# A change to a kernel

A Trainium2 kernel in Tile. Each change is traced through the code before it is run; then its result is given, and at the end why.

## The inputs

From the reference program:

~~~python
D_MODEL = 2048
BATCH = 1
SEQ = 1024
DEPTH = 1
DEC_BATCH = 1
DEC_SEQ = 32
PAST_LEN = 256
CHUNK = 64
Q_BLOCK = 128
D_MIX = D_MODEL
DA_WIDTH = D_MIX // 2
DA_HEADS = 8
DA_V_DIM = DA_WIDTH // DA_HEADS
DA_QK_DIM = DA_V_DIM // 2
RW_WIDTH = D_MIX - DA_WIDTH
RW_HEAD = 64
RW_HEADS = RW_WIDTH // RW_HEAD
RW_LORA_W = 64
RW_LORA_A = 64
ROPE_THETA = 10000.0
NORM_EPS = 1e-6
LNX_EPS = 64e-5
RW_SHIFT_COLS = 3 * RW_WIDTH + RW_LORA_W + RW_LORA_A
IN_COLS = 4 * DA_WIDTH + RW_SHIFT_COLS + RW_WIDTH
NEG_INF = -1e30
kernel_name = "hymba_diffattn_rwkv7_stream_step"
_first_inputs = setup_inputs
_narrow_inputs = setup_inputs
~~~

The reference program's inputs, by name, type and shape:

~~~text
x_prompt: float32 [1, 1024, 2048]
x_sample: float32 [1, 32, 2048]
cache_attn_k: float32 [1, 1, 256, 8, 2, 64]
cache_attn_v: float32 [1, 1, 256, 8, 128]
state_rwkv_wkv: float32 [1, 1, 16, 64, 64]
state_rwkv_shift: float32 [1, 1, 1, 3200]
norm_g: float32 [1, 2048]
w_in: float32 [1, 2048, 8320]
q_norm_g: float32 [1, 64]
k_norm_g: float32 [1, 64]
lambda_q1: float32 [1, 64]
lambda_k1: float32 [1, 64]
lambda_q2: float32 [1, 64]
lambda_k2: float32 [1, 64]
subln_g: float32 [1, 128]
shift_mu: float32 [1, 3200]
w0: float32 [1, 1024]
w_up: float32 [1, 64, 1024]
a0: float32 [1, 1024]
a_up: float32 [1, 64, 1024]
k_k: float32 [1, 1024]
k_a: float32 [1, 1024]
r_k: float32 [1, 16, 64]
lnx_g: float32 [1, 1024]
lnx_b: float32 [1, 1024]
w_out: float32 [1, 2048, 2048]
~~~

## The kernel

This version passes the check below.

~~~python
import math
from contextlib import ExitStack
import numpy as np
import concourse.bacc as bacc
import concourse.bass as bass
import concourse.tile as tile
from concourse import mybir
from concourse.bass_utils import run_bass_kernel_spmd
F32 = mybir.dt.float32
F32R = mybir.dt.float32r
AF = mybir.ActivationFunctionType
ALU = mybir.AluOpType
AX = mybir.AxisListType
PSUM = bass.MemoryType.PSUM
DRAM = bass.MemoryType.DRAM
D = 2048
SEQ = 1024
DEC = 32
PAST = 256
KT = D // 128
NH = 8
NP = 8
L = 64
EPS = 1e-6
LNX_EPS = 64e-5
KAPPA = math.exp(-0.5)
LAM_INIT = 0.8 - 0.6 * math.exp(-0.3 * 0)
SCALE = 64 ** -0.5
NEG = -1e30
NA = 544
NB = 512
XORD_A = list(range(256)) + list(range(1024, 1056)) + list(range(256, 512))
C_ID, C_BLK, C_MASK, C_ST, C_END = 0, 128, 256, 384, 416
P_NG, P_QG, P_KG, P_SUB, P_MU, P_W0, P_A0, P_KK, P_KA, P_RK, P_LG, P_LB, P_SH, P_END = (
    0, 16, 17, 18, 19, 44, 52, 60, 68, 76, 84, 92, 100, 125)
def build(tc, I, O):
    nc = tc.nc
    V, S, G, PE = nc.vector, nc.scalar, nc.gpsimd, nc.tensor
    ctx = ExitStack()
    sb = ctx.enter_context(tc.tile_pool(name="sb", bufs=1))
    ps = ctx.enter_context(tc.tile_pool(name="ps", bufs=1, space=PSUM))
    dr = ctx.enter_context(tc.tile_pool(name="dr", bufs=1, space=DRAM))
    cnt = [0]
    def T(shape, tag, dt=F32, bufs=1):
        cnt[0] += 1
        return sb.tile(shape, dt, tag=tag, name=f"{tag}_{cnt[0]}", bufs=bufs)
    def PT(tag, bufs, shape=(128, 512)):
        cnt[0] += 1
        return ps.tile(list(shape), F32, tag=tag, name=f"{tag}_{cnt[0]}", bufs=bufs)
    def am():
        return PT("am", 1)
    rwb = [0]
    def rm():
        rwb[0] += 1
        return PT(("ch", "Y")[rwb[0] % 2], 1)
    def dma(out, in_):
        nc.sync.dma_start(out, in_)
    def gmul(out, a, b):
        G.tensor_tensor(out, a, b, op=ALU.mult)
    S.preload_act_table_set("natural_log_exp_and_others")
    cst = T([128, C_END], "cst")
    dma(cst, I["consts"])
    par = T([128, P_END], "par")
    dma(par, I["params"])
    ident = cst[:, C_ID:C_ID + 128]
    blk = cst[:, C_BLK:C_BLK + 128]
    mask = cst[:, C_MASK:C_MASK + 128]
    idst = cst[0:64, C_ST:C_ST + 32]
    ones = T([128, 128], "ones")
    V.memset(ones, 1.0)
    cvec = T([128, 4], "cvec")
    V.memset(cvec[:, 0:1], EPS)
    V.memset(cvec[:, 1:2], LNX_EPS)
    V.memset(cvec[:, 2:3], 1.0)
    V.memset(cvec[:, 3:4], 0.0)
    b_eps, b_lnx, b_one = cvec[:, 0:1], cvec[:, 1:2], cvec[:, 2:3]
    neg = T([128, 16], "neg")
    V.tensor_scalar(neg, par[:, P_W0:P_W0 + 16], -1.0, None, ALU.mult)
    subg = T([128, 1], "subg")
    V.tensor_scalar(subg, par[:, P_SUB:P_SUB + 1], 1.0 - LAM_INIT, None, ALU.mult)
    def col(base, i=0):
        return par[:, base + i:base + i + 1]
    lamv = T([128, 4, 64], "t", bufs=4)
    dma(lamv, I["lam"])
    lp = T([128, 2, 64], "t", bufs=4)
    V.tensor_tensor(lp, lamv[:, 0:4:2, :], lamv[:, 1:4:2, :], op=ALU.mult)
    ls = T([128, 2], "ls")
    V.tensor_reduce(ls, lp, AX.X, ALU.add)
    S.activation(ls, ls, AF.Exp)
    neglam = T([128, 1], "neglam")
    V.tensor_tensor(neglam, ls[:, 1:2], ls[:, 0:1], op=ALU.subtract)
    V.tensor_scalar(neglam, neglam, -LAM_INIT, None, ALU.add)
    lamcol = T([64, 1], "lamcol")
    V.memset(lamcol[0:32], 1.0)
    V.tensor_copy(lamcol[32:64], neglam[32:64])
    rstd = T([128, 4], "rstd")
    def stats_b():
        for i in range(4, 8):
            ss = T([128, 2], "ss", bufs=2)
            for j in range(2):
                xt = T([128, 1024], f"E{j}")
                dma(xt, I["x_prompt"][i * 128:(i + 1) * 128, j * 1024:(j + 1) * 1024])
                S.activation(xt, xt, AF.Square, accum_out=ss[:, j:j + 1])
            V.tensor_tensor(rstd[:, i - 4:i - 3], ss[:, 0:1], ss[:, 1:2], op=ALU.add)
        S.activation(rstd, rstd, AF.Ln, bias=b_eps, scale=1.0 / D)
        S.activation(rstd, rstd, AF.Exp, scale=-0.5)
    Sbd = T([128, NP, 2, 64], "Sbd")
    G.memset(Sbd, 0.0)
    prevs = T([128, 25], "prevs")
    G.memset(prevs, 0.0)
    shout = T([128, 2, 25], "shout")
    mixd = [dr.tile([16, 128, n], F32, name=f"mixd{i}") for i, n in enumerate((NA, NB))]
    kpast = dr.tile([NH, 128, 512], F32, name="kpast")
    vpast = dr.tile([NH, 128, 512], F32, name="vpast")
    XH = [None] * KT
    XL = [None] * KT
    def split_x(k, src):
        n = src.shape[-1]
        XH[k] = T([128, n], f"xh{k}", F32R)
        XL[k] = T([128, n], f"xl{k}", F32R)
        S.copy(XH[k], src)
        V.tensor_tensor(XL[k], src, XH[k].bitcast(F32), op=ALU.subtract)
    def prep_a():
        n = NA
        raw = []
        acc = T([128, n], "asg")
        for k, tag in enumerate(["kT", "Vt", "E0", "E1", "aT", "AR", "BKUV", "ms", "ts", "rk", "ca", "MM",
                                 "kk", "P3", "bo", "d"]):
            xr = T([128, n], tag)
            dma(xr, I["xA"][:, k, :])
            raw.append(xr)
            if k == 0:
                S.activation(acc, xr, AF.Square)
            else:
                s2 = T([128, n], "t", bufs=4)
                S.activation(s2, xr, AF.Square)
                V.tensor_tensor(acc, acc, s2, op=ALU.add)
        rb = T([128, n], "q")
        for (c0, m) in ((0, 272), (272, 272)):
            p = am()
            PE.matmul(p[:, :m], ones, acc[:, c0:c0 + m], start=True, stop=True)
            S.activation(rb[:, c0:c0 + m], p[:, :m], AF.Ln, bias=b_eps, scale=1.0 / D)
            S.activation(rb[:, c0:c0 + m], rb[:, c0:c0 + m], AF.Exp, scale=-0.5)
        for k, xr in enumerate(raw):
            V.scalar_tensor_tensor(xr, xr, col(P_NG, k), rb, ALU.mult, ALU.mult)
            split_x(k, xr)
    def prep_b():
        n = NB
        rb = T([128, n], "q")
        for j in range(4):
            dg = T([128, 128], "os", bufs=2)
            V.tensor_scalar(dg, ident, rstd[:, j:j + 1], None, ALU.mult)
            p = am()
            PE.matmul(p[:, :128], ones, dg, start=True, stop=True)
            S.copy(rb[:, 128 * j:128 * j + 128], p[:, :128])
        for k in range(KT):
            xr = T([128, n], "t", bufs=4)
            dma(xr, I["xB"][:, k, :])
            V.scalar_tensor_tensor(xr, xr, col(P_NG, k), rb, ALU.mult, ALU.mult)
            split_x(k, xr)
    wcnt = [0]
    def proj(wsrc, chunks):
        banks = [PT("pj", 3) for _ in chunks]
        ws = []
        hp = tc.high_priority()
        hp.__enter__()
        for g in range(4):
            raw = T([128, 4, 128], "wr", bufs=2)
            dma(raw, wsrc[:, g * 512:(g + 1) * 512].rearrange("p (k f) -> p k f", k=4))
            wh = T([128, 4, 128], "wh", F32R, bufs=3)
            wl = T([128, 4, 128], "wl", F32R, bufs=3)
            S.copy(wh, raw)
            wcnt[0] += 1
            if wcnt[0] % 3 == 0:
                G.tensor_tensor(wl, raw, wh.bitcast(F32), op=ALU.subtract)
            else:
                V.tensor_tensor(wl, raw, wh.bitcast(F32), op=ALU.subtract)
            ws.append((wh, wl))
        hp.__exit__(None, None, None)
        for g, (wh, wl) in enumerate(ws):
            for b, (c0, n) in enumerate(chunks):
                for k in range(4 * g, 4 * g + 4):
                    for m, (w, x) in enumerate(((wh, XH), (wh, XL), (wl, XH))):
                        PE.matmul(banks[b][:, :n], w[:, k % 4, :], x[k][:, c0:c0 + n],
                                  start=(k == 0 and m == 0), stop=(k == KT - 1 and m == 2))
        return [(banks[b], c0, n) for b, (c0, n) in enumerate(chunks)]
    def rsqrt(t, src, scale, bias):
        S.activation(t, src, AF.Ln, bias=bias, scale=scale)
        S.activation(t, t, AF.Exp, scale=-0.5)
    def silu(out, banks):
        for (p, c0, n) in banks:
            S.activation(out[:, c0:c0 + n], p[:, :n], AF.Exp, scale=-1.0)
            S.activation(out[:, c0:c0 + n], out[:, c0:c0 + n], AF.Ln, bias=b_one)
            S.activation(out[:, c0:c0 + n], out[:, c0:c0 + n], AF.Exp, scale=-1.0)
            V.tensor_tensor(out[:, c0:c0 + n], p[:, :n], out[:, c0:c0 + n], op=ALU.mult)
    def halves(n):
        return [(0, n)] if n <= 512 else [(0, n // 2), (n // 2, n - n // 2)]
    def att_unit_proj(half, h):
        n = (NA, NB)[half]
        chunks = [(0, 288), (288, 256)] if half == 0 else [(0, 512)]
        cosT, sinT = ropes[half]
        st = {}
        def qk(which, dst):
            banks = proj(I["w_in"][which * 8 + h], chunks)
            t1 = T([128, n], "t", bufs=4)
            t2 = T([128, n], "t", bufs=4)
            for (p, c0, m) in banks:
                S.activation(t1[:, c0:c0 + m], p[:, :m], AF.Identity,
                             scale=col(P_QG if which == 0 else P_KG))
                S.activation(t2[:, c0:c0 + m], p[:, :m], AF.Square)
            t3 = T([128, n], "t", bufs=4)
            for q in range(4):
                dma(t3[32 * q:32 * q + 32], t1[32 * (q ^ 1):32 * (q ^ 1) + 32])
            for (c0, m) in halves(n):
                pn = am()
                PE.matmul(pn[:, :m], blk, t2[:, c0:c0 + m], start=True, stop=True)
                rsqrt(t2[:, c0:c0 + m], pn[:, :m], 1.0 / 64, b_eps)
            gmul(t1, t1, cosT)
            V.tensor_tensor(t3, t3, sinT, op=ALU.mult)
            V.tensor_tensor(t1, t1, t3, op=ALU.add)
            V.tensor_tensor(dst, t1, t2, op=ALU.mult)
        q = T([128, n], "q")
        qk(0, q)
        kT = T([128, 1024], "kT")
        k0 = 0 if half == 0 else 512
        qk(1, kT[:, k0:k0 + n])
        Vt = T([128, 8, 128], "Vt")
        if half == 0:
            dma(O["kA"][h], kT[:, 0:n])
            dma(kpast[h].rearrange("p (a b) -> p a b", a=2),
                kT[:, 0:576].rearrange("p (a b) -> p a b", a=2)[:, :, 0:256])
        else:
            dma(O["kB"][h], kT[:, 512:1024])
            dma(kT[:, 0:512], kpast[h])
            dma(Vt[:, 0:4, :], vpast[h].rearrange("p (a b) -> p a b", a=4))
        banks = proj(I["w_in"][16 + h], chunks)
        vT = T([128, n], "t", bufs=4)
        for (p, c0, m) in banks:
            S.copy(vT[:, c0:c0 + m], p[:, :m])
        dma(O["vA" if half == 0 else "vB"][h], vT)
        offs = [0, 128, 288, 416] if half == 0 else [0, 128, 256, 384]
        b0 = 0 if half == 0 else 4
        pt = am()
        for j in range(4):
            PE.transpose(pt[:, 128 * j:128 * j + 128], vT[:, offs[j]:offs[j] + 128], ident)
        S.copy(Vt[:, b0:b0 + 4, :], pt.rearrange("p (a b) -> p a b", a=4))
        if half == 0:
            dma(vpast[h].rearrange("p (a b) -> p a b", a=4), Vt[:, 0:4, :])
            pt = am()
            PE.transpose(pt[0:32, 0:128], vT[:, 256:288], ident)
            S.copy(Vt[0:32, 4, :], pt[0:32, 0:128])
        banks = proj(I["w_in"][24 + h], chunks)
        sg = T([128, n], "asg")
        silu(sg, banks)
        return dict(q=q, kT=kT, Vt=Vt, sg=sg, offs=offs)
    def att_finish(o_ps, m, il, sg, c0):
        oj = T([128, 128], "os", bufs=2)
        sm = T([128, 2], "sm", bufs=4)
        S.activation(oj[:m], o_ps, AF.Square, scale=il, accum_out=sm[:m, 0:1])
        rsqrt(sm[:m, 1:2], sm[:m, 0:1], 1.0 / 128, b_eps[:m])
        if not isinstance(il, float):
            V.tensor_tensor(sm[:m, 1:2], sm[:m, 1:2], il, op=ALU.mult)
        os_ = T([128, 128], "os", bufs=2)
        V.tensor_scalar(os_[:m], o_ps, sm[:m, 1:2], None, ALU.mult)
        pt = am()
        PE.transpose(pt[:, 0:m], os_[:m], ident[:m, :m])
        V.scalar_tensor_tensor(sg[:, c0:c0 + m], pt[:, 0:m], subg, sg[:, c0:c0 + m],
                               ALU.mult, ALU.mult)
    def att_unit_down(half, h, st):
        q, kT, Vt, sg, offs = st["q"], st["kT"], st["Vt"], st["sg"], st["offs"]
        for j in range(4):
            qt = j + 4 * half
            nk = (qt + 1) * 128
            qc = offs[j]
            if half == 0:
                segs = [(0, 0, min(nk, 256))] + ([(256, 288, nk - 256)] if nk > 256 else [])
            else:
                segs = [(0, 0, 512), (512, 512, nk - 512)]
            E = [T([128, 1024], "E0"), T([128, 1024], "E1")]
            mx = T([128, 2], "sm", bufs=4)
            l = T([128, 4], "l", bufs=2)
            if half == 0:
                sc = PT("sc", 1, (128, 2, 512))
                scs = [sc[:, 0, :], sc[:, 1, :]]
                for c in range(2):
                    for (d0, s0, m) in segs:
                        PE.matmul(scs[c][:, d0:d0 + m], q[64 * c:64 * c + 64, qc:qc + 128],
                                  kT[64 * c:64 * c + 64, s0:s0 + m], start=True, stop=True)
                V.memset(sc[0:64, :, nk - 64:nk], NEG)
                V.tensor_reduce(mx, sc[:, :, :nk], AX.X, ALU.max)
                V.tensor_scalar(mx, mx, -SCALE, None, ALU.mult)
                for c in range(2):
                    S.activation(E[c][:, :nk], scs[c][:, :nk], AF.Exp, bias=mx[:, c:c + 1],
                                 scale=SCALE, accum_out=l[:, c:c + 1])
            else:
                for c in range(2):
                    sc = PT("sc", 1, (128, 2, 512)).rearrange("p a b -> p (a b)")
                    for (d0, s0, m) in segs:
                        PE.matmul(sc[:, d0:d0 + m], q[64 * c:64 * c + 64, qc:qc + 128],
                                  kT[64 * c:64 * c + 64, s0:s0 + m], start=True, stop=True)
                    V.memset(sc[0:64, nk - 64:nk], NEG)
                    V.tensor_reduce(mx[:, c:c + 1], sc[:, :nk], AX.X, ALU.max)
                    V.tensor_scalar(mx[:, c:c + 1], mx[:, c:c + 1], -SCALE, None, ALU.mult)
                    S.activation(E[c][:, :nk], sc[:, :nk], AF.Exp, bias=mx[:, c:c + 1],
                                 scale=SCALE, accum_out=l[:, c:c + 1])
            V.reciprocal(l[:, 2:4], l[:, 0:2])
            V.scalar_tensor_tensor(l[:, 1:2], l[:, 0:1], neglam, l[:, 3:4], ALU.mult, ALU.mult)
            V.scalar_tensor_tensor(E[0][:, :nk], E[1][:, :nk], l[:, 1:2], E[0][:, :nk],
                                   ALU.mult, ALU.add)
            nb = qt + 1
            aT = T([128, 8, 128], "aT")
            pt = PT("sc", 1, (128, 8, 128))
            for kb in range(nb):
                PE.transpose(pt[:, kb, :], E[0][:, 128 * kb:128 * kb + 128], ident)
            S.copy(aT[:, 0:min(nb, 4), :], pt[:, 0:min(nb, 4), :])
            if nb > 4:
                V.tensor_copy(aT[:, 4:nb, :], pt[:, 4:nb, :])
            po = am()
            for kb in range(nb):
                PE.matmul(po[:, :128], aT[:, kb, :], Vt[:, kb, :], start=(kb == 0), stop=(kb == nb - 1))
            att_finish(po[:, :128], 128, l[:, 2:3], sg, qc)
        if half == 0:
            ck = T([128, 256], "ck")
            dma(ck, I["ckT"][h])
            cv = T([128, 2, 128], "cv")
            dma(cv, I["cv"][:, h, :].rearrange("(j p) d -> p j d", p=128))
            qb = T([128, 64], "qb")
            G.memset(qb, 0.0)
            for c in range(2):
                G.tensor_copy(qb[64 * c:64 * c + 64, 32 * c:32 * c + 32],
                              q[64 * c:64 * c + 64, 256:288])
            p = am()
            PE.matmul(p[0:64, 0:256], qb, ck, start=True, stop=True)
            PE.matmul(p[0:64, 256:288], qb, kT[:, 256:288], start=True, stop=True)
            sx = T([64, 4], "sx")
            V.tensor_reduce(sx[:, 0:1], p[0:64, 0:288], AX.X, ALU.max)
            V.tensor_scalar(sx[:, 0:1], sx[:, 0:1], -SCALE, None, ALU.mult)
            es = T([64, 288], "es")
            S.activation(es, p[0:64, 0:288], AF.Exp, bias=sx[:, 0:1], scale=SCALE,
                         accum_out=sx[:, 1:2])
            V.reciprocal(sx[:, 2:3], sx[:, 1:2])
            cmb = T([64, 32], "cmb")
            V.tensor_scalar(cmb, idst, sx[:, 2:3], lamcol, ALU.mult, ALU.mult)
            p = am()
            for j in range(3):
                m = 128 if j < 2 else 32
                PE.matmul(p[:m, 32 * j:32 * j + 32], es[:, 128 * j:128 * j + m], cmb,
                          start=True, stop=True)
            at = T([128, 3, 32], "at")
            V.tensor_copy(at[:, 0:2, :], p[:, 0:64].rearrange("p (a b) -> p a b", a=2))
            V.tensor_copy(at[0:32, 2, :], p[0:32, 64:96])
            po = am()
            for j in range(3):
                if j < 2:
                    PE.matmul(po[0:32, :128], at[:, j, :], cv[:, j, :], start=(j == 0), stop=False)
                else:
                    PE.matmul(po[0:32, :128], at[0:32, 2, :], Vt[0:32, 4, :], start=False, stop=True)
            att_finish(po[0:32, :128], 32, 1.0, sg, 256)
        dma(mixd[half][h], sg)
    def shift_tile(half, ncnk, banks, j, dst):
        p3 = T([128, ncnk, 65], "p3", bufs=3)
        if half == 0:
            (pa, _, _), (pb, _, _) = banks
            S.copy(p3[:, 0:4, 1:65], pa[:, 0:256].rearrange("p (a b) -> p a b", b=64))
            S.copy(p3[:, 8, 1:33], pa[:, 256:288])
            S.copy(p3[:, 4:8, 1:65], pb[:, 0:256].rearrange("p (a b) -> p a b", b=64))
            G.memset(p3[:, 8, 33:65], 0.0)
            G.tensor_copy(p3[:, 8, 0:1], par[:, P_SH + j:P_SH + j + 1])
            G.tensor_copy(shout[:, 1, j:j + 1], p3[:, 8, 32:33])
        else:
            S.copy(p3[:, :, 1:65], banks[0][0].rearrange("p (a b) -> p a b", b=64))
        G.tensor_copy(p3[:, 1:8, 0], p3[:, 0:7, 64])
        G.tensor_copy(p3[:, 0, 0:1], prevs[:, j:j + 1])
        if half == 0:
            G.tensor_copy(prevs[:, j:j + 1], p3[:, 7, 64:65])
        else:
            G.tensor_copy(shout[:, 0, j:j + 1], p3[:, 7, 64:65])
        d = T([128, ncnk, 64], "d")
        V.tensor_tensor(d, p3[:, :, 0:64], p3[:, :, 1:65], op=ALU.subtract)
        V.scalar_tensor_tensor(dst, d, col(P_MU, j), p3[:, :, 1:65], ALU.mult, ALU.add)
    def lora(half):
        ncnk = (9, 8)[half]
        chunks = [(0, 288), (288, 256)] if half == 0 else [(0, 512)]
        banks = proj(I["w_in"][56], chunks)
        Lt = T([128, ncnk, 64], "lora")
        shift_tile(half, ncnk, banks, 24, Lt)
        S.activation(Lt[0:64], Lt[0:64], AF.Tanh)
        tc.keep_in_program_order(S.preload_act_table_set("natural_log_exp_and_others"))
        return Lt
    def rw_unit_proj(half, i):
        ncnk = (9, 8)[half]
        chunks = [(0, 288), (288, 256)] if half == 0 else [(0, 512)]
        rk = T([128, 2, ncnk, 64], "rk")
        v = T([128, ncnk, 64], "v")
        for t, dst in enumerate((rk[:, 0], rk[:, 1], v)):
            banks = proj(I["w_in"][32 + 8 * t + i], chunks)
            shift_tile(half, ncnk, banks, 8 * t + i, dst)
        if half == 0:
            G.memset(rk[:, 1, 8, 32:64], 0.0)
        banks = proj(I["w_in"][57 + i], chunks)
        sg = T([128, (NA, NB)[half]], "rsg")
        silu(sg, banks)
        return dict(rk=rk, v=v, sg=sg)
    def rw_unit_down(half, i, st, Lt):
        ncnk = (9, 8)[half]
        W = ncnk * 64
        rk, v, sg = st["rk"], st["v"], st["sg"]
        r, k = rk[:, 0], rk[:, 1]
        def flat(t):
            return t.rearrange("p c t -> p (c t)")
        wup = T([128, 128], "wup", bufs=2)
        dma(wup, I["wup"][:, i * 128:(i + 1) * 128])
        ca = T([128, 2, ncnk, 64], "ca")
        for (c0, m) in halves(W):
            for w in range(2):
                p = rm()
                PE.matmul(p[:, :m], wup[64 * w:64 * w + 64], flat(Lt)[64 * w:64 * w + 64, c0:c0 + m],
                          start=True, stop=True)
                S.activation(flat(ca[:, w])[:, c0:c0 + m], p[:, :m], AF.Exp, scale=-1.0,
                             bias=neg[:, 8 * w + i:8 * w + i + 1])
        ca2 = ca.rearrange("p w c t -> p (w c t)")
        S.activation(ca2, ca2, AF.Ln, bias=b_one)
        S.activation(ca2, ca2, AF.Exp, scale=-1.0)
        c_, a = ca[:, 0], ca[:, 1]
        if half == 0:
            G.memset(c_[:, 8, 32:64], 0.0)
        for c in range(ncnk):
            V.tensor_tensor_scan(c_[:, c], ones[:, 0:64], c_[:, c], 0.0, ALU.mult, ALU.add)
        P3 = T([128, ncnk, 65], "P3")
        G.memset(P3[:, :, 0:1], 1.0)
        S.activation(P3[:, :, 1:65], c_, AF.Exp, scale=-KAPPA)
        S.activation(c_, c_, AF.Exp, scale=KAPPA)
        PL = T([128, ncnk], "PL")
        V.tensor_copy(PL, P3[:, :, 64])
        kk = T([128, ncnk, 64], "kk")
        rn = T([128, ncnk, 64], "d")
        S.activation(rn, k, AF.Square, scale=col(P_KK, i))
        for (c0, m) in halves(W):
            p = rm()
            PE.matmul(p[:, :m], blk, flat(rn)[:, c0:c0 + m], start=True, stop=True)
            V.tensor_scalar(flat(rn)[:, c0:c0 + m], p[:, :m], 1e-24, None, ALU.max)
        rsqrt(rn, rn, 1.0, 0.0)
        V.scalar_tensor_tensor(kk, k, col(P_KK, i), rn, ALU.mult, ALU.mult)
        AR = T([128, ncnk, 2, 64], "AR")
        BK = T([128, ncnk, 2, 64], "BKUV")
        V.scalar_tensor_tensor(AR[:, :, 0, :], kk, -1.0, P3[:, :, 0:64], ALU.mult, ALU.mult)
        gmul(kk, kk, a)
        V.tensor_tensor(BK[:, :, 0, :], kk, c_, op=ALU.mult)
        V.tensor_scalar(a, a, -1.0, col(P_KA, i), ALU.add, ALU.mult)
        V.scalar_tensor_tensor(k, a, 1.0, k, ALU.add, ALU.mult)
        V.tensor_tensor(BK[:, :, 1, :], k, c_, op=ALU.mult)
        V.tensor_tensor(AR[:, :, 1, :], r, P3[:, :, 1:65], op=ALU.mult)
        bo = T([128, ncnk, 64], "bo")
        V.scalar_tensor_tensor(bo, r, col(P_RK, i), k, ALU.mult, ALU.mult)
        for (c0, m) in halves(W):
            p = rm()
            PE.matmul(p[:, :m], blk, flat(bo)[:, c0:c0 + m], start=True, stop=True)
            V.tensor_tensor(flat(bo)[:, c0:c0 + m], p[:, :m], flat(v)[:, c0:c0 + m], op=ALU.mult)
        MM = T([128, ncnk, 2, 128], "MM")
        for c0 in range(0, ncnk, 4):
            cn = min(4, ncnk - c0)
            pp = [rm(), rm()]
            for j in range(cn):
                for h in range(2):
                    hr = slice(64 * h, 64 * h + 64)
                    PE.matmul(pp[h][:, 128 * j:128 * j + 128],
                              BK[hr, c0 + j].rearrange("p a t -> p (a t)"),
                              AR[hr, c0 + j].rearrange("p a t -> p (a t)"), start=True, stop=True)
            for h in range(2):
                V.tensor_tensor(MM[:, c0:c0 + cn, h, :],
                                pp[h][:, :128 * cn].rearrange("p (a b) -> p a b", b=128),
                                mask.unsqueeze(1).to_broadcast([128, cn, 128]), op=ALU.mult)
        ng = 2 * ncnk
        MMg = MM.rearrange("p c h t -> p (c h) t")
        dm = dr.tile([2, ng, 32, 32], F32, name=f"dm{half}_{i}", tag="dm", bufs=2)
        for b in range(2):
            dma(dm[b].rearrange("g s t -> s g t"), MMg[32 * b:32 * b + 32, :, 32 * b:32 * b + 32])
        ms = T([2 * ng, 32, 32], "ms")
        dma(ms, dm.rearrange("b g s t -> (b g) s t"))
        ts_ = T([2 * ng, 32, 32], "ts")
        G.memset(ts_, 0.0)
        G.memset(ts_.rearrange("p s t -> p (s t)")[:, 0:1024:33], 1.0)
        for s in range(31):
            m = 31 - s
            tm = T([2 * ng, 272], "tm")[:, :(s + 1) * m].rearrange("p (a b) -> p a b", b=m)
            V.tensor_tensor(tm, ts_[:, 0:s + 1, s:s + 1].to_broadcast([2 * ng, s + 1, m]),
                            ms[:, s:s + 1, s + 1:32].to_broadcast([2 * ng, s + 1, m]), op=ALU.mult)
            V.tensor_tensor(ts_[:, 0:s + 1, s + 1:32], tm, ts_[:, 0:s + 1, s + 1:32], op=ALU.add)
        dt = dr.tile([2, ng, 32, 32], F32, name=f"dt{half}_{i}", tag="dt", bufs=2)
        dma(dt.rearrange("b g s t -> (b g) s t"), ts_)
        return dict(AR=AR, BK=BK, MM=MM, MMg=MMg, dt=dt, PL=PL, bo=bo, v=v, sg=sg)
    def rw_unit_chain(half, i, st):
        ncnk = (9, 8)[half]
        ng = 2 * ncnk
        AR, BK, MM, MMg, dt, PL, bo, v, sg = (
            st[n] for n in ("AR", "BK", "MM", "MMg", "dt", "PL", "bo", "v", "sg"))
        def flat(t):
            return t.rearrange("p c t -> p (c t)")
        TT = T([64, ng, 64], "ca")
        G.memset(TT[32:64, :, 0:32], 0.0)
        for b in range(2):
            dma(TT[32 * b:32 * b + 32, :, 32 * b:32 * b + 32], dt[b].rearrange("g s t -> s g t"))
        t0 = T([32, ng, 32], "kk")
        dma(t0, dt[0].rearrange("g s t -> s g t"))
        u0 = T([32, ng, 32], "P3")
        V.transpose(u0.rearrange("p g t -> p (g t)"), t0.rearrange("p g t -> p (g t)"))
        wt = T([64, ng, 32], "kk")
        for g0 in range(0, ng, 16):
            gn = min(16, ng - g0)
            p = rm()
            for g in range(gn):
                PE.matmul(p[32:64, 32 * g:32 * g + 32], MMg[0:32, g0 + g, 32:64], u0[:, g0 + g, :],
                          start=True, stop=True)
            S.copy(wt[32:64, g0:g0 + gn, :], p[32:64, :32 * gn].rearrange("p (a b) -> p a b", b=32))
        for g0 in range(0, ng, 16):
            gn = min(16, ng - g0)
            p = rm()
            for g in range(gn):
                PE.matmul(p[0:32, 32 * g:32 * g + 32], wt[32:64, g0 + g, :], TT[32:64, g0 + g, 32:64],
                          start=True, stop=True)
            S.copy(TT[0:32, g0:g0 + gn, 32:64], p[0:32, :32 * gn].rearrange("p (a b) -> p a b", b=32))
        BKt = T([128, ncnk, 2, 64], "rk")
        for c0 in range(0, ncnk, 4):
            cn = min(4, ncnk - c0)
            p = rm()
            for j in range(cn):
                PE.transpose(p[:, 128 * j:128 * j + 128], BK[:, c0 + j].rearrange("p a t -> p (a t)"), ident)
            S.copy(BKt[:, c0:c0 + cn].rearrange("p c h t -> p c (h t)"),
                   p[:, :128 * cn].rearrange("p (a b) -> p a b", b=128))
        UV = T([128, ncnk, 2, 64], "BKUV")
        UVf = UV.rearrange("p c h t -> p c (h t)")
        p = rm()
        for j in range(4):
            PE.transpose(p[:, 128 * j:128 * j + 128], flat(v)[:, 128 * j:128 * j + 128], ident)
        pv = p.rearrange("p (a b) -> p a b", b=128)
        S.copy(UVf[64:128, 0:8:2, :], pv[0:64])
        S.copy(UVf[64:128, 1:8:2, :], pv[64:128])
        if half == 0:
            p = rm()
            PE.transpose(p[0:64, 0:128], v[:, 8, :], ident)
            S.copy(UVf[64:128, 8, :], p[0:64, 0:128])
        ngr = 5 if half == 0 else 4
        Y = T([128, ngr, 128], "v")
        order = ([8] if half == 0 else []) + list(range(8))
        for c in order:
            if c == 8:
                S_ = T([128, 2, 64], "S0")
                G.memset(S_, 0.0)
                for h in range(2):
                    dma(S_[64 * h:64 * h + 64, h, :], I["S0"][i, 64 * h:64 * h + 64, :])
            else:
                S_ = Sbd[:, i]
            Sf = S_.rearrange("p h t -> p (h t)")
            ch = PT("ch", 1)
            PE.matmul(ch[:, 0:128], AR[:, c].rearrange("p a t -> p (a t)"), Sf, start=True, stop=False)
            for h in range(2):
                PE.matmul(ch[0:64, 64 * h:64 * h + 64], MM[64:128, c, h, 0:64], UV[64:128, c, h, :],
                          start=False, stop=(h == 1))
            xs = T([64, 128], "xs")
            V.tensor_copy(xs, ch[0:64, 0:128])
            SP = T([128, 2, 64], "SP")
            G.tensor_scalar(SP, S_, PL[:, c:c + 1], None, ALU.mult)
            us = PT("Y", 1)
            for h in range(2):
                PE.matmul(us[0:64, 64 * h:64 * h + 64], TT[:, 2 * c + h, :], xs[:, 64 * h:64 * h + 64],
                          start=True, stop=True)
            V.tensor_copy(UVf[0:64, c, :], us[0:64, 0:128])
            for h in range(2):
                PE.matmul(us[64 * h:64 * h + 64, 128:192], BKt[:, c, h, :], UV[:, c, h, :],
                          start=True, stop=True)
            for h in range(2):
                PE.matmul(ch[64:128, 64 * h:64 * h + 64], MM[:, c, h, 64:128], UV[:, c, h, :],
                          start=False, stop=(h == 1))
            for h in range(2):
                hr = slice(64 * h, 64 * h + 64)
                V.scalar_tensor_tensor(S_[hr, h, :], us[hr, 128:192], PL[hr, c:c + 1], SP[hr, h, :],
                                       ALU.mult, ALU.add)
            if c == 8:
                S.copy(Y[0:64, 4, :], ch[64:128, 0:128])
                G.memset(Y[64:128, 4, :], 0.0)
                for h in range(2):
                    dma(O["wkvs"][i, 64 * h:64 * h + 64, :], S_[64 * h:64 * h + 64, h, :])
            else:
                S.copy(Y[64 * (c % 2):64 * (c % 2) + 64, c // 2, :], ch[64:128, 0:128])
                if c == 7 and half == 1:
                    for h in range(2):
                        dma(O["wkvp"][i, 64 * h:64 * h + 64, :], S_[64 * h:64 * h + 64, h, :])
        Yv = Y.rearrange("p g (h t) -> p (g h) t", h=2)
        nn = 2 * ngr
        gs = T([128, 2, 10], "gs")
        V.tensor_reduce(gs[:, 0, :nn], Yv, AX.X, ALU.add)
        V.tensor_scalar(gs[:, 0, :nn], gs[:, 0, :nn], -1.0 / 64, None, ALU.mult)
        V.tensor_tensor(Yv, Yv, gs[:, 0, :nn].unsqueeze(2).to_broadcast([128, nn, 64]), op=ALU.add)
        sq = T([128, nn, 64], "d")
        S.activation(sq, Yv, AF.Square)
        V.tensor_reduce(gs[:, 1, :nn], sq, AX.X, ALU.add)
        rsqrt(gs[:, 1, :nn], gs[:, 1, :nn], 1.0 / 64, b_lnx)
        V.tensor_tensor(Yv, Yv, gs[:, 1, :nn].unsqueeze(2).to_broadcast([128, nn, 64]), op=ALU.mult)
        p = rm()
        for g in range(4):
            PE.transpose(p[:, 128 * g:128 * g + 128], Y[:, g, :], ident)
        bof = flat(bo)
        V.scalar_tensor_tensor(bof[:, 0:512], p, col(P_LG, i), bof[:, 0:512], ALU.mult, ALU.add)
        if half == 0:
            p2 = rm()
            PE.transpose(p2[:, 0:64], Y[0:64, 4, :], ident[0:64, 0:64])
            V.scalar_tensor_tensor(bof[:, 512:544], p2[:, 0:32], col(P_LG, i), bof[:, 512:544],
                                   ALU.mult, ALU.add)
            parts = [(0, 0, 256), (256, 512, 32), (288, 256, 256)]
        else:
            parts = [(0, 0, 512)]
        for (x0, b0, m) in parts:
            V.scalar_tensor_tensor(sg[:, x0:x0 + m], bof[:, b0:b0 + m], col(P_LB, i), sg[:, x0:x0 + m],
                                   ALU.add, ALU.mult)
        dma(mixd[half][8 + i], sg)
    def prep_mix(half):
        n = (NA, NB)[half]
        for k in range(KT):
            mt = T([128, n], "t", bufs=4)
            dma(mt, mixd[half][k])
            split_x(k, mt)
    def out_proj(half, f):
        n = (NA, NB)[half]
        chunks = [(0, 288), (288, 256)] if half == 0 else [(0, 512)]
        xr = T([128, n], "t", bufs=4)
        dma(xr, I["xA" if half == 0 else "xB"][:, f, :])
        for (p, c0, m) in proj(I["w_out"][f], chunks):
            V.tensor_tensor(xr[:, c0:c0 + m], p[:, :m], xr[:, c0:c0 + m], op=ALU.add)
        dma(O["yA" if half == 0 else "yB"][f], xr)
    ropes = [None, None]
    def load_rope(half):
        n = (NA, NB)[half]
        cs = T([128, n], "cos")
        sn = T([128, n], "sin")
        dma(cs, I["cosA" if half == 0 else "cosB"])
        dma(sn, I["sinA" if half == 0 else "sinB"])
        ropes[half] = (cs, sn)
    prep_a()
    load_rope(0)
    Lt = lora(0)
    rw = None
    for u in range(16):
        half, i = divmod(u, 8)
        if u == 8:
            load_rope(1)
            lt_next = lora(1)
        sa = att_unit_proj(half, i)
        att_unit_down(half, i, sa)
        if u:
            rw_unit_chain((u - 1) // 8, (u - 1) % 8, rw)
        if u == 8:
            Lt = lt_next
        sr = rw_unit_proj(half, i)
        if u == 5:
            stats_b()
        if u == 7:
            prep_b()
        if u == 15:
            prep_mix(0)
        rw = rw_unit_down(half, i, sr, Lt)
    for f in range(8):
        out_proj(0, f)
    rw_unit_chain(1, 7, rw)
    for f in range(8, KT):
        out_proj(0, f)
    prep_mix(1)
    for f in range(KT):
        out_proj(1, f)
    dma(O["shift"], shout)
    ctx.close()
def _tables(pos):
    inv = (np.float32(10000.0) ** (-np.arange(32, dtype=np.float32) / np.float32(32))).astype(np.float32)
    ang = pos.astype(np.float32)[None, :] * inv[:, None]
    c, s = np.cos(ang).astype(np.float32), np.sin(ang).astype(np.float32)
    return (np.ascontiguousarray(np.concatenate([c, c, c, c], 0)),
            np.ascontiguousarray(np.concatenate([-s, s, -s, s], 0)))
def _consts():
    c = np.zeros((128, C_END), np.float32)
    p = np.arange(128)
    c[:, C_ID:C_ID + 128] = np.eye(128)
    c[:, C_BLK:C_BLK + 128] = (p[:, None] // 64) == (p[None, :] // 64)
    t = np.arange(64)
    c[:, C_MASK:C_MASK + 64] = t[None, :] > (p % 64)[:, None]
    c[:, C_MASK + 64:C_MASK + 128] = t[None, :] >= (p % 64)[:, None]
    c[:64, C_ST:C_ST + 32] = (p[:64, None] % 32) == np.arange(32)[None, :]
    return c
def _layout(x):
    x = {k: np.asarray(v) for k, v in x.items()}
    a = {}
    xp, xs = x["x_prompt"][0], x["x_sample"][0]
    a["x_prompt"] = xp
    allx = np.concatenate([xp, xs], 0)
    for nm, order in (("xA", XORD_A), ("xB", list(range(512, 1024)))):
        a[nm] = allx[order].T.reshape(KT, 128, len(order)).transpose(1, 0, 2)
    a["w_in"] = x["w_in"][0].reshape(KT, 128, 65, 128).transpose(2, 1, 0, 3).reshape(65, 128, D)
    a["w_out"] = x["w_out"][0].reshape(KT, 128, KT, 128).transpose(2, 1, 0, 3).reshape(KT, 128, D)
    a["consts"] = _consts()
    posA = np.concatenate([np.arange(256), PAST + np.arange(32), np.arange(256, 512)])
    a["cosA"], a["sinA"] = _tables(posA)
    a["cosB"], a["sinB"] = _tables(np.arange(512, 1024))
    def cols(v):
        return v.reshape(-1, 128).T
    g2 = lambda v: np.tile(v.reshape(64, 1), (2, 1))
    a["params"] = np.concatenate([
        cols(x["norm_g"][0]), g2(x["q_norm_g"][0]), g2(x["k_norm_g"][0]), cols(x["subln_g"][0]),
        cols(x["shift_mu"][0]), cols(x["w0"][0]), cols(x["a0"][0]), cols(x["k_k"][0]), cols(x["k_a"][0]),
        cols(x["r_k"][0].reshape(-1)), cols(x["lnx_g"][0]), cols(x["lnx_b"][0]),
        cols(x["state_rwkv_shift"][0, 0, 0])], 1)
    lam = np.stack([x["lambda_q1"][0], x["lambda_k1"][0], x["lambda_q2"][0], x["lambda_k2"][0]])
    a["lam"] = np.broadcast_to(lam[None], (128, 4, 64))
    a["wup"] = np.concatenate([x["w_up"][0], x["a_up"][0]], 0)
    a["S0"] = x["state_rwkv_wkv"][0, 0].transpose(0, 2, 1).reshape(NP, 128, 64)
    a["ckT"] = x["cache_attn_k"][0, 0].reshape(PAST, NH, 128).transpose(1, 2, 0)
    a["cv"] = x["cache_attn_v"][0, 0]
    return {k: np.ascontiguousarray(v) for k, v in a.items()}
_OUT = {"yA": (16, 128, NA), "yB": (16, 128, NB), "kA": (NH, 128, NA), "kB": (NH, 128, NB),
        "vA": (NH, 128, NA), "vB": (NH, 128, NB), "wkvp": (NP, 128, 64), "wkvs": (NP, 128, 64),
        "shift": (128, 2, 25)}
def kernel(**inputs):
    arrays = _layout(inputs)
    nc = bacc.Bacc("TRN2", target_bir_lowering=False, num_devices=1)
    I = {k: nc.dram_tensor(k, v.shape, mybir.dt.from_np(v.dtype), kind="ExternalInput").ap()
         for k, v in arrays.items()}
    O = {k: nc.dram_tensor(k, s, F32, kind="ExternalOutput").ap() for k, s in _OUT.items()}
    with tile.TileContext(nc) as tc:
        build(tc, I, O)
    r = run_bass_kernel_spmd(nc, [arrays], core_ids=[0]).results[0]
    def tokens(nm):
        A, B = np.asarray(r[nm + "A"]), np.asarray(r[nm + "B"])
        m = A.shape[0]
        A = A.reshape(m * 128, NA).T
        B = B.reshape(m * 128, NB).T
        out = np.empty((SEQ + DEC, m * 128), np.float32)
        out[XORD_A] = A
        out[512:1024] = B
        return out[:SEQ], out[SEQ:]
    yp, ys = tokens("y")
    kp, ks = tokens("k")
    vp, vs = tokens("v")
    st = lambda t: np.ascontiguousarray(np.asarray(t).reshape(16, 64, 64).transpose(0, 2, 1))[None, None]
    sh = np.asarray(r["shift"])
    shf = lambda j: np.ascontiguousarray(sh[:, j, :].T).reshape(1, 1, 1, 3200)
    return (yp[None], ys[None], kp.reshape(1, 1, SEQ, NH, 2, 64), vp.reshape(1, 1, SEQ, NH, 128),
            st(r["wkvp"]), shf(0), ks.reshape(1, 1, DEC, NH, 2, 64), vs.reshape(1, 1, DEC, NH, 128),
            st(r["wkvs"]), shf(1))
~~~

## The check

Each version is built for the chip and then run in the instruction-level simulator with its race detector on. The run must end, and the outputs must be finite and agree with the reference within bounds. A version can fail by a data race, a semaphore race, a deadlock, NaN or inf, wrong values, a read of memory that it has not written, or a refusal by the build. The simulator fills memory that was never written with NaN and refuses most reads of bytes that still belong to an earlier tile. Tile gives a tile its slot at its first write; tiles of one tag take their slots in the order in which the code first writes them, while other ready work may be reordered; a deadlock over slots is found when the kernel is built.

## Change 1, to the kernel above

~~~diff
--- before.py
+++ after.py
@@ -54,6 +54,8 @@
         rwb[0] += 1
         return PT(("ch", "Y")[rwb[0] % 2], 1)
     def dma(out, in_):
+        if out.dtype == F32R:
+            out, in_ = out.bitcast(F32), in_.bitcast(F32)
         nc.sync.dma_start(out, in_)
     def gmul(out, a, b):
         G.tensor_tensor(out, a, b, op=ALU.mult)
@@ -110,7 +112,7 @@
     G.memset(prevs, 0.0)
     shout = T([128, 2, 25], "shout")
     mixd = [dr.tile([16, 128, n], F32, name=f"mixd{i}") for i, n in enumerate((NA, NB))]
-    kpast = dr.tile([NH, 128, 512], F32, name="kpast")
+    kpast = dr.tile([NH, 128, 2, 512], F32R, name="kpast")
     vpast = dr.tile([NH, 128, 512], F32, name="vpast")
     XH = [None] * KT
     XL = [None] * KT
@@ -124,7 +126,7 @@
         n = NA
         raw = []
         acc = T([128, n], "asg")
-        for k, tag in enumerate(["kT", "Vt", "E0", "E1", "aT", "AR", "BKUV", "ms", "ts", "rk", "ca", "MM",
+        for k, tag in enumerate(["Ks", "Vt", "E0", "E1", "aT", "AR", "BKUV", "ms", "ts", "rk", "ca", "MM",
                                  "kk", "P3", "bo", "d"]):
             xr = T([128, n], tag)
             dma(xr, I["xA"][:, k, :])
@@ -135,7 +137,7 @@
                 s2 = T([128, n], "t", bufs=4)
                 S.activation(s2, xr, AF.Square)
                 V.tensor_tensor(acc, acc, s2, op=ALU.add)
-        rb = T([128, n], "q")
+        rb = T([128, n], "Ql")
         for (c0, m) in ((0, 272), (272, 272)):
             p = am()
             PE.matmul(p[:, :m], ones, acc[:, c0:c0 + m], start=True, stop=True)
@@ -146,7 +148,7 @@
             split_x(k, xr)
     def prep_b():
         n = NB
-        rb = T([128, n], "q")
+        rb = T([128, n], "Ql")
         for j in range(4):
             dg = T([128, 128], "os", bufs=2)
             V.tensor_scalar(dg, ident, rstd[:, j:j + 1], None, ALU.mult)
@@ -200,7 +202,7 @@
         chunks = [(0, 288), (288, 256)] if half == 0 else [(0, 512)]
         cosT, sinT = ropes[half]
         st = {}
-        def qk(which, dst):
+        def qk(which):
             banks = proj(I["w_in"][which * 8 + h], chunks)
             t1 = T([128, n], "t", bufs=4)
             t2 = T([128, n], "t", bufs=4)
@@ -218,20 +220,44 @@
             gmul(t1, t1, cosT)
             V.tensor_tensor(t3, t3, sinT, op=ALU.mult)
             V.tensor_tensor(t1, t1, t3, op=ALU.add)
-            V.tensor_tensor(dst, t1, t2, op=ALU.mult)
-        q = T([128, n], "q")
-        qk(0, q)
-        kT = T([128, 1024], "kT")
+            V.tensor_tensor(t1, t1, t2, op=ALU.mult)
+            return t1
+        low, high = slice(0, 64), slice(64, 128)
+        qf = qk(0)
+        Qd = T([128, 2, n], "Qd", F32R)
+        Ql = T([128, n], "Ql", F32R)
+        for c, rows in enumerate((low, high)):
+            S.copy(Qd[rows, c, :], qf[rows])
+            V.tensor_tensor(Ql[rows], qf[rows], Qd[rows, c, :].bitcast(F32), op=ALU.subtract)
+        dma(Qd[high, 0, :], Qd[low, 0, :])
+        dma(Qd[low, 1, :], Qd[high, 1, :])
+        smp = None
+        if half == 0:
+            qb = T([128, 64], "qb")
+            G.memset(qb, 0.0)
+            for c, rows in enumerate((low, high)):
+                G.tensor_copy(qb[rows, 32 * c:32 * c + 32], qf[rows, 256:288])
+            smp = [qb]
+        Ks = T([128, 2, 1024], "Ks", F32R)
         k0 = 0 if half == 0 else 512
-        qk(1, kT[:, k0:k0 + n])
+        kf = qk(1)
+        kl = T([128, n], "t", F32R, bufs=4)
+        for c, rows in enumerate((low, high)):
+            S.copy(Ks[rows, c, k0:k0 + n], kf[rows])
+            V.tensor_tensor(kl[rows], kf[rows], Ks[rows, c, k0:k0 + n].bitcast(F32), op=ALU.subtract)
+        dma(Ks[high, 0, k0:k0 + n], kl[low])
+        dma(Ks[low, 1, k0:k0 + n], kl[high])
+        dma(O["kA" if half == 0 else "kB"][h], kf)
         Vt = T([128, 8, 128], "Vt")
         if half == 0:
-            dma(O["kA"][h], kT[:, 0:n])
-            dma(kpast[h].rearrange("p (a b) -> p a b", a=2),
-                kT[:, 0:576].rearrange("p (a b) -> p a b", a=2)[:, :, 0:256])
+            kb = T([128, 32], "kb")
+            G.tensor_copy(kb, kf[:, 256:288])
+            smp.append(kb)
+            for c in range(2):
+                dma(kpast[h][:, c, :].rearrange("p (a b) -> p a b", a=2),
+                    Ks[:, c, 0:576].rearrange("p (a b) -> p a b", a=2)[:, :, 0:256])
         else:
-            dma(O["kB"][h], kT[:, 512:1024])
-            dma(kT[:, 0:512], kpast[h])
+            dma(Ks[:, :, 0:512], kpast[h])
             dma(Vt[:, 0:4, :], vpast[h].rearrange("p (a b) -> p a b", a=4))
         banks = proj(I["w_in"][16 + h], chunks)
         vT = T([128, n], "t", bufs=4)
@@ -252,7 +278,7 @@
         banks = proj(I["w_in"][24 + h], chunks)
         sg = T([128, n], "asg")
         silu(sg, banks)
-        return dict(q=q, kT=kT, Vt=Vt, sg=sg, offs=offs)
+        return dict(Qd=Qd, Ql=Ql, Ks=Ks, Vt=Vt, sg=sg, offs=offs, smp=smp)
     def att_finish(o_ps, m, il, sg, c0):
         oj = T([128, 128], "os", bufs=2)
         sm = T([128, 2], "sm", bufs=4)
@@ -267,7 +293,14 @@
         V.scalar_tensor_tensor(sg[:, c0:c0 + m], pt[:, 0:m], subg, sg[:, c0:c0 + m],
                                ALU.mult, ALU.mult)
     def att_unit_down(half, h, st):
-        q, kT, Vt, sg, offs = st["q"], st["kT"], st["Vt"], st["sg"], st["offs"]
+        Qd, Ql, Ks, Vt, sg, offs = st["Qd"], st["Ql"], st["Ks"], st["Vt"], st["sg"], st["offs"]
+        def scores(out, c, qc, segs):
+            rows = slice(64 * c, 64 * c + 64)
+            for (d0, s0, m) in segs:
+                PE.matmul(out[:, d0:d0 + m], Qd[:, c, qc:qc + 128], Ks[:, c, s0:s0 + m],
+                          start=True, stop=False)
+                PE.matmul(out[:, d0:d0 + m], Ql[rows, qc:qc + 128], Ks[rows, c, s0:s0 + m],
+                          start=False, stop=True)
         for j in range(4):
             qt = j + 4 * half
             nk = (qt + 1) * 128
@@ -283,9 +316,7 @@
                 sc = PT("sc", 1, (128, 2, 512))
                 scs = [sc[:, 0, :], sc[:, 1, :]]
                 for c in range(2):
-                    for (d0, s0, m) in segs:
-                        PE.matmul(scs[c][:, d0:d0 + m], q[64 * c:64 * c + 64, qc:qc + 128],
-                                  kT[64 * c:64 * c + 64, s0:s0 + m], start=True, stop=True)
+                    scores(scs[c], c, qc, segs)
                 V.memset(sc[0:64, :, nk - 64:nk], NEG)
                 V.tensor_reduce(mx, sc[:, :, :nk], AX.X, ALU.max)
                 V.tensor_scalar(mx, mx, -SCALE, None, ALU.mult)
@@ -295,9 +326,7 @@
             else:
                 for c in range(2):
                     sc = PT("sc", 1, (128, 2, 512)).rearrange("p a b -> p (a b)")
-                    for (d0, s0, m) in segs:
-                        PE.matmul(sc[:, d0:d0 + m], q[64 * c:64 * c + 64, qc:qc + 128],
-                                  kT[64 * c:64 * c + 64, s0:s0 + m], start=True, stop=True)
+                    scores(sc, c, qc, segs)
                     V.memset(sc[0:64, nk - 64:nk], NEG)
                     V.tensor_reduce(mx[:, c:c + 1], sc[:, :nk], AX.X, ALU.max)
                     V.tensor_scalar(mx[:, c:c + 1], mx[:, c:c + 1], -SCALE, None, ALU.mult)
@@ -320,22 +349,19 @@
                 PE.matmul(po[:, :128], aT[:, kb, :], Vt[:, kb, :], start=(kb == 0), stop=(kb == nb - 1))
             att_finish(po[:, :128], 128, l[:, 2:3], sg, qc)
         if half == 0:
-            ck = T([128, 256], "ck")
+            qb, kb = st["smp"]
+            sm_ = T([128, 1024], "E0")
+            ck = sm_[:, 0:256]
             dma(ck, I["ckT"][h])
-            cv = T([128, 2, 128], "cv")
+            cv = sm_[:, 256:512].rearrange("p (j d) -> p j d", j=2)
             dma(cv, I["cv"][:, h, :].rearrange("(j p) d -> p j d", p=128))
-            qb = T([128, 64], "qb")
-            G.memset(qb, 0.0)
-            for c in range(2):
-                G.tensor_copy(qb[64 * c:64 * c + 64, 32 * c:32 * c + 32],
-                              q[64 * c:64 * c + 64, 256:288])
             p = am()
             PE.matmul(p[0:64, 0:256], qb, ck, start=True, stop=True)
-            PE.matmul(p[0:64, 256:288], qb, kT[:, 256:288], start=True, stop=True)
+            PE.matmul(p[0:64, 256:288], qb, kb, start=True, stop=True)
             sx = T([64, 4], "sx")
             V.tensor_reduce(sx[:, 0:1], p[0:64, 0:288], AX.X, ALU.max)
             V.tensor_scalar(sx[:, 0:1], sx[:, 0:1], -SCALE, None, ALU.mult)
-            es = T([64, 288], "es")
+            es = sm_[0:64, 512:800]
             S.activation(es, p[0:64, 0:288], AF.Exp, bias=sx[:, 0:1], scale=SCALE,
                          accum_out=sx[:, 1:2])
             V.reciprocal(sx[:, 2:3], sx[:, 1:2])
@@ -346,7 +372,7 @@
                 m = 128 if j < 2 else 32
                 PE.matmul(p[:m, 32 * j:32 * j + 32], es[:, 128 * j:128 * j + m], cmb,
                           start=True, stop=True)
-            at = T([128, 3, 32], "at")
+            at = sm_[:, 800:896].rearrange("p (j q) -> p j q", j=3)
             V.tensor_copy(at[:, 0:2, :], p[:, 0:64].rearrange("p (a b) -> p a b", a=2))
             V.tensor_copy(at[0:32, 2, :], p[0:32, 64:96])
             po = am()
@@ -382,11 +408,21 @@
         ncnk = (9, 8)[half]
         chunks = [(0, 288), (288, 256)] if half == 0 else [(0, 512)]
         banks = proj(I["w_in"][56], chunks)
-        Lt = T([128, ncnk, 64], "lora")
+        Lt = T([128, ncnk, 64], "d")
         shift_tile(half, ncnk, banks, 24, Lt)
         S.activation(Lt[0:64], Lt[0:64], AF.Tanh)
         tc.keep_in_program_order(S.preload_act_table_set("natural_log_exp_and_others"))
-        return Lt
+        W = ncnk * 64
+        Lf = Lt.rearrange("p c t -> p (c t)")
+        Ls = T([128, 2, W], "lora", F32R)
+        ll = T([128, W], "kk", F32R)
+        for w in range(2):
+            rows = slice(64 * w, 64 * w + 64)
+            S.copy(Ls[rows, w, :], Lf[rows])
+            V.tensor_tensor(ll[rows], Lf[rows], Ls[rows, w, :].bitcast(F32), op=ALU.subtract)
+        dma(Ls[64:128, 0, :], ll[0:64])
+        dma(Ls[0:64, 1, :], ll[64:128])
+        return Ls
     def rw_unit_proj(half, i):
         ncnk = (9, 8)[half]
         chunks = [(0, 288), (288, 256)] if half == 0 else [(0, 512)]
@@ -408,14 +444,21 @@
         r, k = rk[:, 0], rk[:, 1]
         def flat(t):
             return t.rearrange("p c t -> p (c t)")
-        wup = T([128, 128], "wup", bufs=2)
-        dma(wup, I["wup"][:, i * 128:(i + 1) * 128])
+        wup = T([128, 2, 128], "wup")
+        dma(wup, I["wup"][:, :, i * 128:(i + 1) * 128])
+        wuh = T([128, 2, 128], "wuh", F32R)
+        S.copy(wuh, wup)
+        wul = T([128, 128], "wul", F32R)
+        for w in range(2):
+            rows = slice(64 * w, 64 * w + 64)
+            V.tensor_tensor(wul[rows], wup[rows, w, :], wuh[rows, w, :].bitcast(F32), op=ALU.subtract)
         ca = T([128, 2, ncnk, 64], "ca")
         for (c0, m) in halves(W):
             for w in range(2):
                 p = rm()
-                PE.matmul(p[:, :m], wup[64 * w:64 * w + 64], flat(Lt)[64 * w:64 * w + 64, c0:c0 + m],
-                          start=True, stop=True)
+                rows = slice(64 * w, 64 * w + 64)
+                PE.matmul(p[:, :m], wuh[:, w, :], Lt[:, w, c0:c0 + m], start=True, stop=False)
+                PE.matmul(p[:, :m], wul[rows], Lt[rows, w, c0:c0 + m], start=False, stop=True)
                 S.activation(flat(ca[:, w])[:, c0:c0 + m], p[:, :m], AF.Exp, scale=-1.0,
                              bias=neg[:, 8 * w + i:8 * w + i + 1])
         ca2 = ca.rearrange("p w c t -> p (w c t)")
@@ -708,7 +751,8 @@
         cols(x["state_rwkv_shift"][0, 0, 0])], 1)
     lam = np.stack([x["lambda_q1"][0], x["lambda_k1"][0], x["lambda_q2"][0], x["lambda_k2"][0]])
     a["lam"] = np.broadcast_to(lam[None], (128, 4, 64))
-    a["wup"] = np.concatenate([x["w_up"][0], x["a_up"][0]], 0)
+    wa = np.stack([x["w_up"][0], x["a_up"][0]], 1)
+    a["wup"] = np.concatenate([wa, wa], 0)
     a["S0"] = x["state_rwkv_wkv"][0, 0].transpose(0, 2, 1).reshape(NP, 128, 64)
     a["ckT"] = x["cache_attn_k"][0, 0].reshape(PAST, NH, 128).transpose(1, 2, 0)
     a["cv"] = x["cache_attn_v"][0, 0]
~~~

### Trace

1. The diff in order.
- `dma`: bitcasts both sides to F32 when `out` is F32R.
- `kpast`: becomes `[NH,128,2,512]` F32R in DRAM.
- `prep_a`: tag `kT` becomes `Ks`. `prep_a`/`prep_b`: `rb` moves from tag `q` to `Ql`.
- `qk`: returns `t1` (tag `t`, 4 slots) instead of writing `dst`.
- `att_unit_proj`: new `Qd`, `Ql`, `Ks`, `kl` (tag `t`), `kb`; `qb` is built here; the K outputs and `kpast` traffic change.
- `att_unit_down`: `scores` issues two F32R matmuls per segment; `ck`, `cv`, `es`, `at` become slices of one `E0` tile.
- `lora`: `Lt` moves from tag `lora` to tag `d`; new `Ls` (tag `lora`) and `ll` (tag `kk`).
- `rw_unit_down`: `wup` is `[128,2,128]`, with new `wuh`, `wul`; two matmuls per `p`.
- Host: `wup` is stacked and duplicated over both partition halves.

2. DMA dtype. Could an F32R copy on `nc.sync` count as a cast? The Trainium skill's DMA page says a float32r destination always casts and that casting needs SWDGE. The new line views both sides as F32. All F32R destinations (`Qd`, `Ks`, `kpast`) have F32R sources (`Qd`, `kl`, `Ks`, `kpast`), and `Ls` is fed from `ll`. The widths stay four bytes, so these are plain copies.

3. `kpast`. The write per c is `Ks[:, c, 0:576]` split into two runs of 288, keeping 256 of each: columns 0..255 and 288..543, which skips the 32 sample tokens. The destination is 512 wide. The read fills `Ks[:, :, 0:512]` from `kpast[h]`, shape `[128,2,512]`. For half 1, `Ks[..., 512:1024]` comes from this projection. Every byte has a writer before its read.

4. Slots of tag `t` in `att_unit_proj`, four in all. `qk(0)` takes t1, t2, t3 and returns t1 as `qf`. `qf` is read by `Qd`, `Ql` and `qb`, all written ahead of `qk(1)`. `qk(1)` needs three: one free slot, then those of t2 and t3, or `qf`, whose readers need only `Qd`, `Ql` and `qb` slots. Then `kl` makes four with `kf`, t2, t3. The accessors of its predecessors in that slot all come earlier in code order and do not need `kl`. `vT` follows and needs the release of one of these, such as t2 or t3, whose last readers are the earlier multiply and add. No circle there.

5. Score arithmetic. For c=0: `Qd[low,0]` and `Qd[high,0]` both hold rounded q; `Ks[low,0]` holds rounded k and `Ks[high,0]` its remainder. The 128-row matmul gives qh·kh + qh·kl. The second, `Ql[rows]` with `Ks[rows,0]`, adds ql·kh. For c=1 the halves are mirrored: `Ks[low,1]` gets `kl[high]`. Segments with half 0, nk=384: columns 0..255 start and stop, then 256..383 start and stop in the same bank. The second start clears written-bits of a group already closed, and the PSUM page says data are kept. Half 1 puts its segments at 0 and 512, separate banks. Sound.

6. `sm_` in `E0`. Slices: ck 0..255, cv 256..511, es 512..799, at 800..895, disjoint. `at` is read for j<2 over all rows and for j=2 on rows 0..31, both written. `es[:, 256:288]` lies inside the written 288. The previous `E0` is last read by the transposes of j=3, which need no later slot. Closed.

7. Space grew, so the new total is added up per partition (32-byte rounding). Constants and small state including `Sbd`: 7456. `t` 8704, `E0`/`E1` 8192, `xh`/`xl` 69632, `asg` 2176: 96160. `Ks` 8192, `Vt`+`aT` 8192, `AR`+`BKUV` 9216, `ms`+`ts` 8192, `rk`+`ca` 9216, `MM` 9216: 148384. `kk` 2304, `P3` 2368, `bo` 2304, `d` 2560, `Qd` 4352, `Ql` 2176, `os` 1024: 165472. `wr`,`wh`,`wl` 16384, `p3` 7104, `v` 2560, `rsg` 2176, `tm` 1088, rope 4352: 199136. `lora` 4608, `wup`+`wuh`+`wul` 2560, chain small tiles 1696, sample and softmax small tiles 736: 208736. The skill's usable figure is about 208 KiB, 212992. About 4256 bytes remain, so it fits.

8. `lora`, tag `d`. `T` defaults to `bufs=1`, and every use of `d` takes that default: one slot. The lines are
`Lt = T([128, ncnk, 64], "d")`, then `shift_tile(half, ncnk, banks, 24, Lt)`.
Inside `shift_tile`:
`d = T([128, ncnk, 64], "d")`
`V.tensor_tensor(d, p3[:, :, 0:64], p3[:, :, 1:65], op=ALU.subtract)`
`V.scalar_tensor_tensor(dst, d, col(P_MU, j), p3[:, :, 1:65], ALU.mult, ALU.add)`.
Which tile takes the slot first? Slots go at first write, so the inner `d` takes it at the subtract, after `prep_a`'s `d` raw tile is released by `split_x(15, xr)`. `Lt` is `dst`, and its first write is the `scalar_tensor_tensor`.

9. Can `Lt` get its slot? It needs the inner `d` released. Release waits for all accessors of `d`, and the accessor left is that same `scalar_tensor_tensor`, which reads `d`. The instruction must therefore finish before it can receive its output slot. Could the reverse order help? `Lt` has no write before that instruction, so no. In the earlier code `dst` had tag `lora`, and in `rw_unit_proj` it is `rk` or `v`; those never met tag `d`. The first trip is `lora(0)`, half 0, straight after `prep_a` and `load_rope(0)`; it is reached unconditionally.

10. Remaining places. `ll` in `kk` follows the finished raw tile of `prep_a`, or `kk` of the previous `rw_unit_down`, with no circle of its own. `Ls` rows: `Ls[0:64,0]` and `Ls[64:128,1]` from the copies, the other halves by DMA; `wuh` holds the weights on both halves because the host duplicates them. That algebra is right, as in step 5.

11. Weighing. DMA legality, segment groups, space and indices closed. The tag `d` circle needs no particular schedule: one instruction reads the only slot's holder and must allocate that same slot. The forecast is a slot deadlock reported when the kernel is built, at `lora(0)`.

Verdict before the run: it deadlocks (chance of passing: 3 in 100).

### Result

The version deadlocked.

~~~text
DeadlockException: Deadlock detected!
Tile S0_830_4590 (needed by I-4591, InstMemset from kernel.py::591) is waiting for a slot of tag 'S0' of pool 'sb' (bufs=1); all of that tag's slots are held by S0_514_2791.
Tile cos_2644_14697 (needed by I-14699, InstDMACopy from kernel.py::59) is waiting for a slot of tag 'cos' of pool 'sb' (bufs=1); all of that tag's slots are held by cos_83_270.
Tile sin_2645_14698 (needed by I-14700, InstDMACopy from kernel.py::59) is waiting for a slot of tag 'sin' of pool 'sb' (bufs=1); all of that tag's slots are held by sin_84_271.
Tile wup_936_5330 (needed by I-5331, InstDMACopy from kernel.py::59) is waiting for a slot of tag 'wup' of pool 'sb' (bufs=1); all of that tag's slots are held by wup_620_3531.
Tile wuh_621_3533 (needed by I-3534, InstTensorCopy from kernel.py::450) is waiting for a slot of tag 'wuh' of pool 'sb' (bufs=1); all of that tag's slots are held by wuh_305_1734.
Tile ts_647_3638 (needed by I-3639, InstMemset from kernel.py::524) is waiting for a slot of tag 'ts' of pool 'sb' (bufs=1); all of that tag's slots are held by ts_331_1839.
Tile d_99_396 (needed by I-409, InstTensorScalarPtr from kernel.py::406) is waiting for a slot of tag 'd' of pool 'sb' (bufs=1); all of that tag's slots are held by d_101_407.
Tile qb_700_3889 (needed by I-3890, InstMemset from kernel.py::237) is waiting for a slot of tag 'qb' of pool 'sb' (bufs=1); all of that tag's slots are held by qb_384_2090.
Tile p3_287_1587 (needed by I-1591, InstMemset from kernel.py::393) is waiting for a slot of tag 'p3' of pool 'sb' (bufs=3); all of that tag's slots are held by p3_100_397, p3_255_1317, p3_271_1452.
Tile wh_301_1623 (needed by I-1625, InstTensorCopy from kernel.py::174) is waiting for a slot of tag 'wh' of pool 'sb' (bufs=3); all of that tag's slots are held by wh_292_1605, wh_295_1611, wh_298_1617.
[cut]
~~~

## Trying a fix

Steps 8 and 9 found this fault: `d_99_396` is `Lt`, first written by I-409, and `d_101_407` is the inner `d` that I-409 reads in `shift_tile`. A repair must give `Lt` a tag idle in both `lora` calls; `P3` is wide enough.

~~~diff
--- before.py
+++ after.py
@@ -409,5 +409,5 @@
         chunks = [(0, 288), (288, 256)] if half == 0 else [(0, 512)]
         banks = proj(I["w_in"][56], chunks)
-        Lt = T([128, ncnk, 64], "d")
+        Lt = T([128, ncnk, 64], "P3")
         shift_tile(half, ncnk, banks, 24, Lt)
         S.activation(Lt[0:64], Lt[0:64], AF.Tanh)
~~~

I-409 then reads `d` and writes another tag. `P3` is free after `split_x` in `prep_a` and, for `lora(1)`, after unit 7's `rw_unit_down`; its chain's `u0` comes later. `Lt` needs 2304 bytes against the slot's 2368, so the space total stays. The risk left is a fault that the deadlock hid, such as the build's view of float32r matmul operands filled by bitcast DMAs, or the rounding bounds. Chance of passing: 80 in 100.

The patched version passed the check.

The run confirms that giving `Lt` tag `P3` breaks the cycle and that nothing hidden behind it fails the check; the patched version was not run on a chip. The patch cures the fault and keeps the rest of the change. A tag idle in both `lora` calls is one repair, not the only one as the try says: a second slot for every use of tag `d` would also give `Lt` a slot beside the temporary, and its 2560 bytes fit in the 4256 that step 7 leaves; that version was not run. `Lt` now shares one slot with the `P3` tiles of `prep_a` and `rw_unit_down` and with `u0`, so it must wait for the holder before it, and the next one waits for it.

## Why change 1 failed

The deciding rule comes from the check's text: a slot is given at a tile's first write, so an instruction that makes the first write of one tile while it reads the holder of that tag's only slot can never run. Before the change `Lt` had tag `lora`, and the other `dst` tiles use `rk` and `v`, so the output of `shift_tile` and its temporary never shared a tag.

On a chip. The build stops while the instructions are being ordered, so no program exists and nothing reaches a chip.

The trace in hindsight. Steps 8 and 9 decided it, and both hold.

Step 4's claim that tag `t` has no circle, and step 7's claim that the tiles fit, are supported by the patched version, which keeps those lines and passed.

To carry over. When a tile is moved to another tag, check whether the helper that first writes it also holds a temporary of that tag: with `bufs=1`, an instruction reading the temporary while first writing the tile can never get its slot.
